# A change to a kernel

A Trainium2 kernel in raw Bass. Each change is traced through the code before it is run; then its result is given, and at the end why.

## The inputs

From the reference program:

~~~python
D_MODEL = 1024
BATCH = 1
SEQ = 512
DEPTH = 1
CHUNK = 64
N_META = 16
Q_BLOCK = 128
HEAD_DIM = 64
ROPE_DIM = HEAD_DIM // 4
ROPE_THETA = 500000.0
SB_HEADS = 8
DSA_HEADS = 8
KV_LATENT = 128
NOPE_DIM = HEAD_DIM - ROPE_DIM
IDX_HEADS = 8
IDX_DIM = 64
TOPK_MAX = 256
N_GROUPS = 4
EXP_PER_GROUP = 8
N_EXPERTS = N_GROUPS * EXP_PER_GROUP
TOP_E = 2
D_EXPERT = 512
EXPERT_BLOCK = 128
NORM_EPS = 1e-6
SB_W = SB_HEADS * HEAD_DIM
DSA_W = DSA_HEADS * HEAD_DIM
SPLITS = (SB_W, SB_W, SB_W, DSA_W, KV_LATENT, ROPE_DIM, IDX_HEADS * IDX_DIM, IDX_DIM, IDX_HEADS, D_MODEL, D_MODEL)
IN_WIDTH = 3 * SB_W + DSA_W + KV_LATENT + ROPE_DIM + IDX_HEADS * IDX_DIM + IDX_DIM + IDX_HEADS + 2 * D_MODEL
D_MIX = D_MODEL
CONV_CH = D_MIX // 2
CONV_GROUPS = 8
CONV_K = 3
N_HEADS = 8
N_KV_HEADS = 2
ATTN_WIDTH = N_HEADS * HEAD_DIM
KV_WIDTH = N_KV_HEADS * HEAD_DIM
IN_WIDTH_2 = 3 * CONV_CH + ATTN_WIDTH + 2 * KV_WIDTH
WINDOW = 128
BLOCK = 128
N_BUCKETS = 32
MAX_DISTANCE = 128
def setup_inputs(seed=0):
    out = dict(first_inputs(seed))
    for name, value in second_inputs(seed + 1).items():
        if name != "x":
            out[name + "_2"] = value
    return out
def setup_inputs(seed=0):
    import zlib
    import numpy as np
    out = dict(_drawn_inputs(seed))
    spreads = {}
    factors = {'b_group': 2.943,
     'b_router': 2.982,
     'q_norm_g_2': 4.786,
     'k_norm_g_2': 4.656,
     'sinks_2': 200.0}
    for name, (base, spread) in spreads.items():
        noise = np.random.default_rng([zlib.crc32(name.encode()), seed]).standard_normal(out[name].shape)
        drawn = base * np.exp(spread * noise) if base else spread * noise
        out[name] = jnp.asarray(drawn.astype(out[name].dtype))
    for name, factor in factors.items():
        out[name] = (out[name] * factor).astype(out[name].dtype)
    return out
~~~

## The kernel

This version passes the check below. Parts that the changes do not touch are left out, as marked.

~~~python
import numpy as np
import concourse.bass as bass
from concourse import mybir
from concourse.alu_op_type import AluOpType as ALU
from contextlib import ExitStack
from functools import partial
F32 = mybir.dt.float32
F32R = mybir.dt.float32r
U32 = mybir.dt.uint32
I32 = mybir.dt.int32
F16 = mybir.dt.float16
ACT = mybir.ActivationFunctionType
AX = mybir.AxisListType.X
# ... lines 14 to 20 left out
        self.sem, self.by, self.n, self.at, self.total = sem, by, 0, {}, None
# ... lines 22 to 40 left out
    def then_inc(self, sem, value):
        return self
# ... lines 43 to 47 left out
    def wait_ge(self, sem, value):
        if value > self.seen.get(id(sem), 0):
            self.seen[id(sem)] = value
            if not self.counting:
                self.eng.wait_ge(sem, value)
# ... lines 53 to 71 left out
        self.tensor_reduce, self.reciprocal = self.of(eng.tensor_reduce), self.of(eng.reciprocal)
# ... lines 73 to 107 left out
        self.ac = counter(name + "_act") if "ac" in has else None
        self.dv = counter(name + "_dve") if "dv" in has else None
        self.po = counter(name + "_pool") if "po" in has else None
# ... lines 111 to 120 left out
def build(nc, A, ctx):
    with nc.sbuf_tensor("arena", [128, ARENA], F32) as AR:
        pass
    PS = ctx.enter_context(nc.psum_tensor("psum", [128, 8, 512], F32))
# ... lines 125 to 131 left out
    def alias(off, words):
        if (off, words) not in names:
            with ExitStack() as before:
                if off:
                    before.enter_context(nc.sbuf_tensor(f"before_{off}_{words}", [128, off], F32))
# ... lines 137 to 141 left out
    def at(off, n):
        return AR[:, off:off + n]
    def at3(off, a, b):
        return AR[:, off:off + a * b].rearrange("p (a b) -> p a b", a=a)
    def short(off, n):
        return AR[:, off:off + n // 2].bitcast(F16)
# ... lines 148 to 152 left out
    CST = at(O_CST, C_N)
# ... lines 154 to 156 left out
    IDENT = CST[:, C_ID:C_ID + 128]
# ... lines 158 to 161 left out
    IO = CST[:, C_IOTA:C_IOTA + 128]
# ... lines 163 to 168 left out
    OW = O_WORK
# ... lines 170 to 351 left out
        dv.tensor_tensor(v[:, 1], raw, v[:, 0].bitcast(F32), ALU.subtract).then_inc(*P.dv("split", i))
    def proj_pe(pe):
        bank = [None] * 8
# ... lines 355 to 393 left out
        bank[6] = bank[7] = N1.dv["mean"]
# ... lines 395 to 407 left out
        bank[4] = bank[5] = P.dv["ckt"]
        project(17, 6, FULL, 0)
        bank[6] = bank[7] = P.dv["kk raw"]
# ... lines 411 to 417 left out
        bank[1] = P.dv["ckv", 0]
        pe.transpose(PS[0:16, 2, 0:128], CKT[:, 512:528], IDENT).then_inc(*P.pe("ckv", 1))
        bank[2] = P.dv["ckv", 1]
# ... lines 421 to 436 left out
        bank[0] = P.dv["wi"]
# ... lines 438 to 484 left out
        step[0] = 0
# ... lines 486 to 584 left out
    S = Stage(counter, "stick", "pe ac dv po")
# ... lines 586 to 642 left out
        bank = [None] * 8
# ... lines 644 to 693 left out
        ac.activation(e, e, ACT.Exp, scale=-1.0).then_inc(*S.ac())
        ac.wait_ge(*S.ac.now())
        ac.activation(e, e, ACT.Ln, bias=1.0).then_inc(*S.ac(*name))
# ... lines 697 to 720 left out
    step = [0]
    def sums(dv, count):
        for _ in range(count):
# ... lines 724 to 766 left out
        po.affine_select(out=x, in_=x, pattern=[[1, 128]], compare_op=ALU.is_gt, fill=0.0,
                         base=0, channel_multiplier=-1).then_inc(*S.po(*name))
# ... lines 769 to 807 left out
    def sparse_pe(pe):
        bank = [None] * 8
# ... lines 810 to 826 left out
        def index(n):
            nk, np_, w = keys_of(n)
            for j in range(4):
                for i in range(np_):
                    for x in range(2):
                        p0, b = 64 * x, 2 * x + i
                        claim(b)
                        ins = pe.matmul(PS[:, b, 0:w], QI[p0:p0 + 64, j, 128 * n:128 * n + 128],
                                        (KID if x else KIX)[p0:p0 + 64, i * w:i * w + w], True, True)
                        if i == np_ - 1:
                            ins.then_inc(*D.pe("index", n, 2 * j + x))
                        bank[b] = D.ac["index", n, 2 * j + x]
# ... lines 839 to 889 left out
    def sparse_ac(ac):
# ... lines 891 to 898 left out
        def index(n):
            nk, np_, w = keys_of(n)
            for h in range(8):
                b = 2 * (h % 2)
                if n or h > 1:
                    ac.wait_ge(*(D.dv["score", n, h - 2] if h > 1 else D.dv["score", n - 1, h + 6]))
                ac.wait_ge(*D.pe["index", n, h])
                ac.activation(RS[h % 2][:, 0:nk].rearrange("p (a b) -> p a b", a=np_), PS[:, b:b + np_, 0:w], ACT.Relu).then_inc(
                    *D.ac("index", n, h))
# ... lines 908 to 912 left out
        before = None
        for n in range(4):
            nk, _, _ = keys_of(n)
# ... lines 916 to 945 left out
    def sparse_dv(dv):
        def view(n, x):
            nk, np_, _ = keys_of(n)
# ... lines 949 to 961 left out
        def best(n):
            nk, _, _ = keys_of(n)
# ... lines 964 to 979 left out
        for _ in best(0):
            pass
        before = None
        for n in range(4):
            nk, np_, w = keys_of(n)
            following = iter(())
            if n < 3:
                scores(n + 1)
                following = best(n + 1)
# ... lines 989 to 1326 left out
        def own():
            dv.wait_ge(*R.dv.now())
# ... lines 1329 to 1453 left out
        po.indirect_dma_start(out=XR[g % 2], out_offset=None, in_=xu,
                              in_offset=bass.IndirectOffsetOnAxis(ap=XI[:, g:g + 1].bitcast(U32), axis=0),
                              bounds_check=T - 1, oob_is_err=False).then_inc(*d_x[g % 2]("x", g))
    def store_y(po, s, x, inc):
        po.indirect_dma_start(out=yb, out_offset=bass.IndirectOffsetOnAxis(ap=YI[:, s:s + 1].bitcast(U32), axis=0),
                              in_=YS[x], in_offset=None, bounds_check=4 * T + 127, oob_is_err=False).then_inc(*inc)
# ... lines 1460 to 1472 left out
    def place(i, kk):
# ... lines 1474 to 1735 left out
    def combine_ac(ac):
        def first(n):
# ... lines 1738 to 1758 left out
    X = XT[:, :, META:TK]
# ... lines 1760 to 1813 left out
        def own():
            dv.wait_ge(*FN.dv.now())
# ... lines 1816 to 1842 left out
    def final_dv(dv, ahead):
        def own():
            dv.wait_ge(*FN.dv.now())
        def rest(k):
# ... lines 1847 to 1863 left out
        dv.tensor_tensor(W2[:, 12:16], W2[:, 4:8], W2[:, 8:12], ALU.mult).then_inc(*FN.dv("both"))
# ... lines 1865 to 1920 left out
    def mix_pe(pe):
        final_pe(pe)
        before = [None] * 8
# ... lines 1924 to 1977 left out
        def turned(n):
            kc0, _ = width(n)
# ... lines 1980 to 1990 left out
        def values(n):
            kc0, _ = width(n)
# ... lines 1993 to 2049 left out
        before[3] = F.dv["score", 3]
# ... lines 2051 to 2058 left out
        before[0], before[1], before[2], before[6] = F.dv["mean", 3], F.dv["normed", 3], F.dv["normed", 3], F.ac["y square", 3]
# ... lines 2060 to 2077 left out
    def mix_ac(ac):
# ... lines 2079 to 2094 left out
        def exponentials(n):
            kc0, _ = width(n)
# ... lines 2097 to 2102 left out
        def turned(n):
            kc0, _ = width(n)
# ... lines 2105 to 2172 left out
    def mix_dv(dv):
        ahead = splits_dv(dv)
        def own():
            dv.wait_ge(*F.dv.now())
# ... lines 2177 to 2211 left out
        def turned(n):
            kc0, _ = width(n)
# ... lines 2214 to 2239 left out
        def split(r):
# ... lines 2241 to 2291 left out
        split(3)
# ... lines 2293 to 2301 left out
    N3, K = Stage(counter, "norm3", "pe ac dv"), Stage(counter, "keys", "pe ac dv")
    d_keys, d_xs, d_hl, d_hrest, d_xl = (dma_counter(x) for x in ("keys", "xs", "hl", "hrest", "xl"))
    H2 = at3(OW, 8, T)
    KEYS = at3(O_TEMP + 1536, 16, 128)
    xs = nc.dram_tensor("xs", [128, 8, 512], F32, kind="Internal").ap()
    hs = nc.dram_tensor("hs", [128, 8, 512], F32, kind="Internal").ap()
    DT, SMALL_T = 320, 64
# ... lines 2309 to 2311 left out
    O_QP = o
    QP = [at3(o + 2048 * i, 4, T) for i in range(2)]; o += 4096
    SS = [at3(o + 512 * i, 4, 128) for i in range(2)]; o += 1024
    TM = at3(o, 4, 128); o += 512
    assert o <= 2 * O_TEMP
# ... lines 2317 to 2323 stand in the diff
    OWN, EQ = ([[short(x + y + 1024 * i, 2048).rearrange("p (i a) -> p i a", i=16) for i in range(2)] for x in (O_QP, O_EQ)]
               for y in (0, 2048))
# ... lines 2326 to 2334 stand in the diff
    SF3 = TI[:, 0:2].rearrange("p n h k -> p (n h k)").rearrange("p (h k) -> p h k", h=16)
    EQ3 = [x.rearrange("p (h k i) -> p h k i", h=4, k=16) for x in (at(O_IT, 1024), at(O_IT + 1536 + 1024 + 128 + 512, 1024))]
    NUM3 = PI[2].rearrange("p h k -> p (h k)")
    SMX = at(o, 8); o += 8
# ... lines 2339 to 2341 left out
    PXS = at(o, 128); o += 128
    IDX = at(o, 128); o += 128
    IDXT = at(o, 64); o += 64
# ... lines 2345 to 2347 left out
    NUM2 = at(OW + 4096, 128)
    NUMF = at(OW + 4352, 128)
    PX2 = at(OW + 4224, 128)
    EQS = [short(x, 2048).rearrange("p (s g a t) -> p s g a t", s=2, g=4, t=2) for x in (OW, OW + 2048, O_IT)]
    UPW, LOW = ([short(x + 512 * y, 1024).rearrange("p (g a t) -> p g a t", g=4, t=2) for x, y in places]
# ... lines 2353 to 2359 stand in the diff
    ID16 = short(OW + 4960, 128)
    ONE16 = 32768.0
    WQ = (0, 2, 3, 1)
    Y = Stage(counter, "first products", "pe ac po")
# ... lines 2364 to 2373 left out
    d_fu = [dma_counter(f"first{i}") for i in range(5)]
# ... lines 2375 to 2383 left out
    def norm3_sums(pe, i):
        pe.wait_ge(*N3.ac["square", i])
        for n in range(4):
            first = i == 0 and n == 0
# ... lines 2388 to 2393 left out
    def keys_sp(sp):
# ... lines 2395 to 2400 left out
        for x, those in enumerate(FIRST_IN):
            if x:
                sp.wait_ge(*(Y.pe["product", 1] if x == 4 else K.pe["q", 3 if x == 3 else x - 1, 3]))
# ... lines 2404 to 2406 left out
        wait_all(sp, K)
        sp.wait_ge(*d_xs["hs"])
    def keys_pe(pe):
        def scores(c):
            i, f = c // 4, c % 4
            pe.wait_ge(*K.ac["q", i, f])
            if i:
                pe.wait_ge(*K.ac["s", c - 4])
# ... lines 2415 to 2441 left out
        for u in range(8):
# ... lines 2443 to 2445 left out
            else:
                pe.wait_ge(*K.ac["q", 3, u])
# ... lines 2448 to 2453 left out
        wait_all(pe, K)
        pe.wait_ge(*d_xs["hs"])
    def out_first(ac, u):
        ac.wait_ge(*Y.pe["product", u])
        ac.activation(FP[u], PS[:, u % 3, 0:DT], ACT.Copy).then_inc(*Y.ac("out", u))
    def keys_ac(ac):
        def scores(c):
            if c > 1:
                ac.wait_ge(*K.dv["best", c - 2])
            ac.wait_ge(*K.pe["s", c])
            ac.activation(SS[c % 2], PS[:, 4 + c % 4, :].rearrange("p (a b) -> p a b", a=4), ACT.Copy).then_inc(*K.ac("s", c))
# ... lines 2465 to 2467 left out
        def query_split(c):
            ac.wait_ge(*ring[WQ[c // 4]]["wq", c // 4])
            if c > 1:
                ac.wait_ge(*K.pe["q", (c - 2) // 4, (c - 2) % 4])
# ... lines 2472 to 2480 left out
        for k in range(8):
            ac.wait_ge(*K.dv["rows", k])
            ac.activation(H2[:, k, :], H2[:, k, :], ACT.Identity, bias=MOD[:, 24 + k:25 + k]).then_inc(*N3.ac("shift", k))
        for c in range(16):
            i, f = c // 4, c % 4
            if i > 1:
                ac.wait_ge(*K.pe["s", c - 8])
            ac.wait_ge(*K.pe["q", i, f])
            ac.activation(QP[i % 2][:, f, :], PS[:, f, :], ACT.Copy).then_inc(*K.ac("q", i, f))
# ... lines 2490 to 2497 left out
        first_split(6)
        out_first(ac, 0)
        out_first(ac, 1)
# ... lines 2501 to 2506 stand in the diff
        va, vb = SV[:, :, 2 * h, :], SV[:, :, 2 * h + 1, :]
        eng.tensor_tensor(CU[:, :, 0:16], va[:, :, 0:1].to_broadcast([128, 4, 16]), vb, ALU.add).then_inc(*inc(False))
        for a0, a1, w, c in ((1, 4, 8, 16), (4, 8, 4, 40)):
# ... lines 2510 to 2514 left out
    def keys_dv(dv):
        def own():
            dv.wait_ge(*K.dv.now())
        def sums(h):
            own()
            pair_sums(dv, h, lambda last: K.dv())
            return pairs(h)
        def pairs(h):
            return [(CU[:, n, :], CV[:, n, :], TV[:, n, h, :], TI[:, n, h, :]) for n in range(4)]
        def top16(items, *name):
            own()
            for src, _, v, _ in items:
                dv.max(v[:, 0:8], src).then_inc(*K.dv())
            own()
            for src, _, v, x in items:
                dv.max_index(x[:, 0:8].bitcast(U32), v[:, 0:8], src).then_inc(*K.dv())
            for src, tmp, v, _ in items:
                dv.match_replace(tmp, v[:, 0:8], src, -3.0e38).then_inc(*K.dv())
            own()
            for _, tmp, v, _ in items:
                dv.max(v[:, 8:16], tmp).then_inc(*K.dv())
            own()
            for k, (_, tmp, v, x) in enumerate(items):
                dv.max_index(x[:, 8:16].bitcast(U32), v[:, 8:16], tmp).then_inc(
# ... lines 2539 to 2542 left out
        dv.reciprocal(RR[:, 0:4], RW[:, 0:4]).then_inc(*N3.dv("scale"))
# ... lines 2544 to 2547 left out
        for k in range(8):
            dv.wait_ge(*Y.ac["rows", k])
            dv.scalar_tensor_tensor(query_rows(k)[:, 1], H2[:, k, :], MOD[:, 24 + k:25 + k], query_rows(k)[:, 0].bitcast(F32),
                                    ALU.add, ALU.subtract).then_inc(*K.dv("rows", k))
        for c in range(16):
            dv.wait_ge(*K.ac["s", c])
# ... lines 2554 to 2563 left out
        dv.tensor_copy(SF, SI.bitcast(U32)).then_inc(*K.dv("index"))
        wait_all(dv, K)
    def keys_po(po):
# ... lines 2567 to 2570 left out
        def first_rest(u):
            po.wait_ge(*Y.ac["upper", u])
            po.tensor_tensor(FUL[u][:, :], at(FU[u] + 1024, 1024), FUH[u][:, :].bitcast(F32), ALU.subtract).then_inc(
                *Y.po("lower", u))
        def sums(h):
            po.wait_ge(*K.dv["best", 2 * h + 1])
# ... lines 2577 to 2590 left out
        wait_all(po, K)
        po.wait_ge(*d_xs["hs"])
    G = Stage(counter, "gather", "pe ac dv po")
# ... lines 2594 to 2596 left out
    FB = 3 * RING
# ... lines 2598 to 2615 left out
    assert o <= O_IT
# ... lines 2617 to 2620 left out
    H2T2 = at(o, 1024); o += 1024
    QUARTER_OF = [0, 0, 1, 1, 2, 2, 3, 3, 0, 0, 0, 0, 0, 0]
    ROWS_OF = [at(x, 1024) for x in [o, o + 1024] + rows]
    H2S = at3(FB + 8 * DT, 8, 512 - DT)
    assert FB + 8 * DT + 8 * (512 - DT) == O_TEMP
    assert o + 2048 <= 52624
    LEAD = 2
    QUADS_OF = (32, 32, 16)
# ... lines 2629 to 2636 stand in the diff
    def tile_of(q4):
        return min(q4 // 32, 2)
    def g_of(x):
# ... lines 2640 to 2643 left out
    OCTS = QUADS // 2
    def codes_of(n):
        return PS[:, 6, 128:384] if n == 1 else PS[:, 7, 0:256]
    def low_by_scalar(o8):
        return 2 if o8 % 2 else 0
    def turned16(n):
        there = PS[:, 6, 256:512] if n == 1 else PS[:, 7, 0:256]
        return there.bitcast(F16).rearrange("p (s t) -> p s t", s=4)
    def of_oct(o8):
        m = tile_of(2 * o8)
        t0 = 8 * o8 - 128 * m
        return m, turned16(m)[:, :, t0:t0 + 8].rearrange("p s (g t) -> p s g t", g=4)
    PARTS = ((0, 0), (0, 4), (1, 0), (1, 4))
    IPARTS = ((0, 0), (0, 8), (1, 0), (1, 8))
    def own_indices(s, h):
# ... lines 2659 to 2684 stand in the diff
            for x4 in range(QUADS_OF[m]):
                q4 = FIRST[m] + x4
                o8, b = q4 // 2, q4 % 6
# ... lines 2688 to 2691 left out
                if q4 > 5:
                    pe.wait_ge(*G.ac["g", q4 - 6])
                for x in range(4):
                    t = 4 * (q4 % 2) + x
                    for part in (UPW, LOW):
# ... lines 2697 to 2704 stand in the diff
        def own(n):
            if n:
                ac.wait_ge(*Y.pe["product", 7])
            if n == 2:
                ac.wait_ge(*G.po["own", 1, 1, 8])
            for s, i in IPARTS:
                ac.activation(OWN[n > 0][s][:, i:i + 8].rearrange("p i (h k) -> p i h k", h=8),
                              SF[:, n].rearrange("p (h s) i -> p s i h", s=2)[:, s, i:i + 8].unsqueeze(3).to_broadcast([128, 8, 8, 16]),
                              ACT.Copy).then_inc(*G.ac("own", n, s, i))
        def codes(n):
# ... lines 2715 to 2723 stand in the diff
            i = o8 % NB
            ac.wait_ge(*G.dv["first8", o8])
            low = low_by_scalar(o8)
            for x in range(2):
                ac.activation(UPW[i][:, 3, :, x], EQS[i][:, 0, 3, :, x], ACT.Copy, scale=WSC[:, 0, o8, x:x + 1]).then_inc(
                    *(G.ac("hot", o8) if x and not low else G.ac()))
# ... lines 2730 to 2744 stand in the diff
            weighted(o8)
        for m in range(3):
            for x4 in range(QUADS_OF[m]):
                q4 = FIRST[m] + x4
                if q4 % 2 == 0 and q4 // 2 + LEAD < OCTS:
                    weighted(q4 // 2 + LEAD)
                x, y4 = q4 // 16, q4 % 16
# ... lines 2752 to 2754 left out
                ac.wait_ge(*G.pe["g", q4])
                ac.activation(g_of(x)[:, :, 4 * y4:4 * y4 + 4, :], PS[:, q4 % 6, :].rearrange("p (x a r) -> p a x r", x=4, r=4),
                              ACT.Copy, scale=1.0 / ONE16).then_inc(*G.ac("g", q4))
                if q4 == EARLY_SPLIT:
                    split_act(ac, 0)
                n, step = chosen_in(q4)
                if step == EXPS:
# ... lines 2762 to 2866 stand in the diff
                dv.tensor_copy(IDXT.bitcast(U32), PS[:, 7, 448:512]).then_inc(*G.dv())
            o0 = t0 // 8
# ... lines 2869 to 2875 stand in the diff
            if o8 >= NB:
                dv.wait_ge(*G.pe["g", 2 * (o8 - NB) + 1])
            for s in range(2):
                dv.tensor_tensor(EQS[i][:, s], IO2.rearrange("p (a t) -> p a t", t=2).unsqueeze(1).to_broadcast([128, 4, 128, 2]),
                                 there[:, s].unsqueeze(2).to_broadcast([128, 4, 128, 2]), ALU.is_equal).then_inc(
                    *(G.dv("eq8", o8) if s else G.dv("first8", o8)))
        def weighted(o8):
            i, (m, there) = o8 % NB, of_oct(o8)
            dv.wait_ge(*G.dv["first8", o8])
            dv.tensor_tensor(UPW[i][:, 0:3], EQS[i][:, 0, 0:3], there[:, 2, 0:3].unsqueeze(2).to_broadcast([128, 3, 128, 2]),
# ... lines 2886 to 2894 stand in the diff
        for m in range(3):
            for x4 in range(QUADS_OF[m]):
                q4 = FIRST[m] + x4
                o8 = q4 // 2 + LEAD
                if q4 % 2 == 0 and o8 < OCTS:
                    equal(o8)
# ... lines 2901 to 2909 stand in the diff
            po.wait_ge(*G.ac["own", n, s, i])
            eq = EQ[n > 0][s][:, i:i + 8, :]
            po.tensor_tensor(eq, eq, OWN[n > 0][s][:, i:i + 8, :], ALU.mult).then_inc(*G.po("own", n, s, i))
# ... lines 2913 to 2920 left out
        for m in range(3):
            for x4 in range(QUADS_OF[m]):
                q4 = FIRST[m] + x4
                if q4 % 2 == 0 and q4 // 2 + LEAD < OCTS:
                    weighted(q4 // 2 + LEAD)
# ... lines 2926 to 2933 stand in the diff
                if q4 == EARLY_SPLIT + 2:
                    po.wait_ge(*E.ac["split", 0])
                    po.tensor_tensor(SPL[0][:, 1024:2048], at(RAW[0], 1024), SPL[0][:, 0:1024].bitcast(F32), ALU.subtract).then_inc(
                        *G.po("split"))
    E = Stage(counter, "dense", "pe ac dv")
# ... lines 2939 to 2944 left out
    FEW, REST, ROUNDS = SMALL_T, 128, 32
    DOTS, FEW_DOTS, SUMS = {}, {}, {}
    for k in range(FEW):
        FEW_DOTS.setdefault(3 + 52 * k // FEW, []).append(k)
# ... lines 2949 to 2951 left out
    WEIGHTS = {56: "few", 146: "rest"}
    ROUND = {63 + 175 * r // 31: r for r in range(ROUNDS)}
    FOLD = {240: "few", 244: "rest"}
    ROWS_IN_TURN = []
    for j in range(len(UNITS)):
        ROWS_IN_TURN += [("few dot", k, 0) for k in FEW_DOTS.get(j, [])]
# ... lines 2958 to 2974 left out
    def dense_sp(sp):
# ... lines 2976 to 2982 left out
        sp.dma_start(out=H2S, in_=hs[:, :, DT:512]).then_inc(*d_hrest("rest"))
# ... lines 2984 to 2987 left out
        sp.wait_ge(*G.dv["px2"])
        sp.wait_ge(*G.dv["idx", 2])
# ... lines 2990 to 3021 left out
        for c in range(6, len(UNITS) // 2):
            if c == 40:
                sp.wait_ge(*E.dv["idx", 3])
# ... lines 3025 to 3027 left out
        sp.wait_ge(*E.dv["fold", "rest", 7])
        sp.wait_ge(*E.dv["fold", "few", 7])
# ... lines 3030 to 3040 left out
    def dense_po(po):
        wait_all(po, G)
        po.wait_ge(*d_small.end())
        for i, (kind, k, c) in enumerate(ROWS_IN_TURN):
# ... lines 3045 to 3053 left out
            if i >= len(ROWS_OF):
                was, before, _ = ROWS_IN_TURN[i - len(ROWS_OF)]
                po.wait_ge(*(E.pe["round", before] if was == "round" else E.dv[was, before]))
            if (kind, k) == ("dot", 0):
                po.wait_ge(*E.dv["idx", 3])
            if kind == "dot":
                src, column = A["u_rows"], IDX[:, k:k + 1]
            elif kind == "few dot":
                src, column = A["u_rows"], IDX2[:, k:k + 1]
            elif kind == "sum":
                src, column = A["v_rows"], IDX[:, k:k + 1]
            else:
                src, column = A["v_rows"], IDXT[:, 32 * c + k:32 * c + k + 1]
            po.indirect_dma_start(out=ROWS_OF[i % len(ROWS_OF)], out_offset=None, in_=src,
                                  in_offset=bass.IndirectOffsetOnAxis(ap=column.bitcast(U32), axis=0)).then_inc(
                *d_rows[i % len(ROWS_OF)]("row", i))
    def dense_pe(pe):
        def gather_round(r):
# ... lines 3072 to 3075 left out
                for c in range(2):
                    p = 64 * half + 32 * c
                    ins = pe.matmul(PS[p:p + 32, 6, :], W32[r % 4][:, c, :],
                                    rows_of("round", r, c)[0][:, 512 * half:512 * half + 512], r == 0, r == ROUNDS - 1)
# ... lines 3080 to 3092 stand in the diff
            for c in range(2):
                p = 64 * c
                ins = pe.matmul(PS[p:p + 64, 6, 0:64], Z2[p:p + 64, :], IDENT[p:p + 64, p:p + 64], True, True)
            ins.then_inc(*E.pe("wt"))
        def fold_few():
            pe.wait_ge(*E.ac["few sum"])
            for k in range(4):
                ins = pe.transpose(PS[:, 6, 128 * k:128 * k + 128], H2T2[:, 128 * k:128 * k + 128], IDENT)
            ins.then_inc(*E.pe("fold", "few"))
        def fold_rest():
            pe.wait_ge(*E.dv["sum", REST - 1])
            pe.wait_ge(*E.dv["fold", "few", 7])
            pe.wait_ge(*E.ac["gelu", 127])
            for k in range(8):
                ins = pe.transpose(PS[:, 6 + k // 4, 128 * (k % 4):128 * (k % 4) + 128], H2T[:, 128 * k:128 * k + 128], IDENT)
            ins.then_inc(*E.pe("fold", "rest"))
# ... lines 3109 to 3121 left out
        def turn(n):
            pe.wait_ge(*E.ac["turned", n])
            pe.wait_ge(*E.dv["turned", n])
            for k in range(8):
                rows = TURNED_ROWS[n][:, 128 * k:128 * k + 128]
                if n < 2:
                    ins = pe.transpose(PS[:, 2 * n + k // 4, 128 * (k % 4):128 * (k % 4) + 128], rows, IDENT)
# ... lines 3129 to 3140 stand in the diff
                rows_of_hidden("rest")
            if x > 8 and kind == "u":
                pe.wait_ge(*(E.ac["gelu", x - 1] if x > 9 else E.ac["rows"]))
# ... lines 3144 to 3155 left out
            if WEIGHTS.get(j - 2) == "few":
# ... lines 3157 to 3159 left out
            if j in FOLD:
                (fold_rest if FOLD[j] == "rest" else fold_few)()
        for n in (0, 2, 1):
            for x in TAIL:
                pe.wait_ge(*E.dv["split", unit("v", x)])
# ... lines 3165 to 3171 left out
    def split_act(ac, j):
# ... lines 3173 to 3179 left out
        ac.activation(SPL[j % 5][:, 0:1024], at(RAW[(j // 2) % 3] + 1024 * (j % 2), 1024), ACT.Copy).then_inc(*E.ac("split", j))
    def dense_ac(ac):
        def split(j):
# ... lines 3183 to 3193 left out
        for j, (kind, x) in enumerate(UNITS):
# ... lines 3195 to 3210 left out
            if j in WEIGHTS:
                few = WEIGHTS[j] == "few"
# ... lines 3213 to 3222 left out
    def dense_dv(dv):
        def split(j):
# ... lines 3225 to 3249 left out
        def choice():
            def own():
                dv.wait_ge(*E.dv.now())
            ti = TI[:, 3].bitcast(U32)
            weights = PXS.rearrange("p (h k) -> p h k", h=8)
# ... lines 3255 to 3269 left out
            dv.scalar_tensor_tensor(PI[0], PI[2], -48.0, PI[0], ALU.add, ALU.max).then_inc(*E.dv())
            own()
            dv.tensor_scalar(PI[1], PI[0], 8.0, 8.0, ALU.mult, ALU.add).then_inc(*E.dv())
            dv.tensor_scalar(PI[3], PI[0], 4.0, 24.0, ALU.mult, ALU.add).then_inc(*E.dv())
            yield
            own()
            dv.scalar_tensor_tensor(PI[1], PI[0], 16.0, PI[1], ALU.mult, ALU.min).then_inc(*E.dv())
            own()
            dv.scalar_tensor_tensor(PI[3], PI[0], 48.0, PI[3], ALU.add, ALU.min).then_inc(*E.dv())
            yield
            own()
            dv.tensor_tensor(PI[1], PI[1], PI[3], ALU.min).then_inc(*E.dv())
            own()
            dv.tensor_tensor(PI[1], PI[2], PI[1], ALU.subtract).then_inc(*E.dv())
            yield
            dv.tensor_reduce(SMX, weights, AX, ALU.add).then_inc(*E.dv())
            own()
            dv.reciprocal(SMX, SMX).then_inc(*E.dv())
            own()
            dv.tensor_tensor(weights, weights, SMX.unsqueeze(2).to_broadcast([128, 8, 16]), ALU.mult).then_inc(*E.dv())
            yield
            for i, (s, h) in enumerate(PARTS):
                eq = EQ3[i % 2]
# ... lines 3293 to 3297 left out
                dv.tensor_tensor(eq, eq, own_indices(s, h), ALU.mult).then_inc(*E.dv())
                yield
                own()
                dv.tensor_reduce(IAB[s].rearrange("p (h k) -> p h k", h=8)[:, h:h + 4], eq, AX, ALU.add).then_inc(*E.dv())
                yield
# ... lines 3303 to 3305 left out
            dv.tensor_copy(IDX.bitcast(U32), NUM3).then_inc(*E.dv("idx", 3))
            yield
# ... lines 3308 to 3312 left out
        split(1)
# ... lines 3314 to 3317 left out
        split(2)
# ... lines 3319 to 3323 left out
        third = choice()
        for j, (kind, x) in enumerate(UNITS):
            if j + AHEAD < len(UNITS):
# ... lines 3327 to 3336 stand in the diff
                if x == 4:
                    weigh(8)
                lower(x + 4, gated(x + 4))
            for k in FEW_DOTS.get(j, []):
                row, there = rows_of("few dot", k, 0)
                dv.wait_ge(*E.ac["few rows"])
                dv.wait_ge(*there)
                dv.tensor_tensor_reduce(row, row, H2T2, 1.0, 0.0, ALU.mult, ALU.add, Z2[:, k:k + 1]).then_inc(*E.dv("few dot", k))
# ... lines 3345 to 3349 left out
            for k in SUMS.get(j, []):
# ... lines 3351 to 3355 left out
                else:
                    dv.wait_ge(*E.dv["w", "rest"])
                    dv.tensor_scalar(H2T, row, ZS[:, 0:1], None, ALU.mult).then_inc(*E.dv("sum", 0))
            if j in WEIGHTS:
                dv.wait_ge(*E.ac["z", WEIGHTS[j]])
                if WEIGHTS[j] == "few":
                    dv.wait_ge(*d_small.end())
                    dv.tensor_tensor(Z2, Z2, PXS2, ALU.mult).then_inc(*E.dv("w", "few"))
                else:
                    dv.tensor_tensor(ZS, ZS, PXS, ALU.mult).then_inc(*E.dv("w", "rest"))
            if WEIGHTS.get(j - 2) == "few":
                dv.wait_ge(*E.pe["wt"])
                dv.tensor_copy(WT, PS[:, 6, 0:64]).then_inc(*E.dv("wt"))
                dv.tensor_tensor(BOTH, IDENT[:, 0:64], IDENT[:, 64:128], ALU.add).then_inc(*E.dv("both"))
# ... lines 3370 to 3377 left out
            if j in FOLD:
                few = FOLD[j] == "few"
                dv.wait_ge(*d_xl["x"])
                dv.wait_ge(*E.pe["fold", FOLD[j]])
                for k in range(8):
                    c = 128 * (k % 4)
                    src = PS[:, 6, c + 64 * (k // 4):c + 64 * (k // 4) + 64] if few else PS[:, 6 + k // 4, c:c + 128]
                    dst = X[:, k, DT:DT + FEW] if few else X[:, k, DT + FEW:T]
                    dv.scalar_tensor_tensor(dst, src, MOD[:, 40 + k:41 + k], dst, ALU.mult, ALU.add).then_inc(
# ... lines 3387 to 3390 left out
        def folded(n):
            dv.wait_ge(*E.pe["turned", n])
            for k in range(8):
                if n == 2:
                    src, dst = PS[:, 4, 64 * k:64 * k + 64], X[:, k, 256:DT]
                else:
                    src, dst = PS[:, 2 * n + k // 4, 128 * (k % 4):128 * (k % 4) + 128], X[:, k, 128 * n:128 * n + 128]
# ... lines 3398 to 3533 left out
~~~

## The check

Each version is built for the chip and then run in the instruction-level simulator with its race detector on. The run must end, and the outputs must be finite and agree with the reference within bounds. A version can fail by a data race, a semaphore race, a deadlock, NaN or inf, wrong values, a read of memory that it has not written, or a refusal by the build. The simulator fills memory that was never written with NaN and refuses most reads of bytes that still belong to an earlier tile. The race detector takes semaphore waits and drains, with what follows from them, as order. Queue order serves between TensorE's matmuls and transposes, except in the row-tile case below; on another engine it does not order a compute instruction's write after an earlier compute instruction's read, whatever the distance. It also counts as data races, when nothing orders them, two engines on one PSUM bank and 32-partition quadrant, reads included; two matmuls from different row tiles of one tiling mode into one bank and quadrant; and two Pool instructions in which different Q7 cores both read or both write the same 16 partitions, the cores being counted from each operand's start partition. A wait on an engine's compute instruction covers its earlier compute instructions. Most reads of SBUF or PSUM bytes last written under another tensor's name are refused, padding included.

## Change 1, to the kernel above

~~~diff
--- before.py
+++ after.py
@@ -2317,7 +2317,7 @@
     o = 2 * O_TEMP
     SV = at(o, 1024).rearrange("p (n h k) -> p n h k", n=4, h=16); o += 1024
     SI = at(o, 1024).rearrange("p (n h k) -> p n h k", n=4, h=16); o += 1024
-    SF = short(o, 1024).rearrange("p (n h k) -> p n h k", n=4, h=16); o += 1024
+    SF = short(o + 512, 1024).rearrange("p (n h k) -> p n h k", n=4, h=16); o += 1024
     CU, CV = at3(o, 4, 64), at3(o + 256, 4, 64); o += 512
     O_EQ = o
     o += 4096
@@ -2326,9 +2326,10 @@
     O_IT = o
     o += 1536
     TV, TI = (at(o + 512 * i, 512).rearrange("p (n h k) -> p n h k", n=4, h=8) for i in range(2)); o += 1024
-    PX = at3(o, 8, 16); o += 128
+    O_TV = o - 1024
+    o += 128
     PI = [at3(o + 128 * i, 8, 16) for i in range(4)]
-    PH = [short(o + x, 128) for x in (0, 64, 256, 320)]; o += 512
+    PH = [short(o + 192 * i, 384) for i in range(2)]; o += 512
     O_NA = o; o += 1024
     O_IAB = o
     IAB = [at(o + 128 * i, 128) for i in range(2)]; o += 256
@@ -2353,7 +2354,11 @@
                 for places in (((OW + 1024, 0), (OW + 3072, 0), (O_IT + 1024, 0)), ((OW + 1024, 1), (OW + 3072, 1), (O_NA, 0))))
     IO2 = short(O_NA + 512, 256)
     IAB16 = [short(OW + 5024 + 64 * i, 128) for i in range(2)]
-    WHL = [short(O_IAB + 64 * i, 128) for i in range(2)]
+    WHL = [short(O_TV + 192 * i, 384) for i in range(2)]
+    RANK, CAP_AT = (short(O_IT + 192 * i, 384) for i in range(2))
+    EIGHTHS, QUARTERS = (at(O_IT + 384 + 384 * i, 384).bitcast(U32) for i in range(2))
+    PX = at3(O_IT + 1152, 24, 16)
+    SUMS24 = at(O_NA, 24)
     IOR = short(O_IAB + 128, 128).rearrange("p (i a) -> p i a", i=16)
     WSC = at(OW + 4480, 160).rearrange("p (s o x) -> p s o x", s=2, x=2)
     PARTS16 = short(OW + 4640, 2 * DT).rearrange("p (s t) -> p s t", s=2)
@@ -2501,6 +2506,13 @@
         first_split(7)
         out_first(ac, 2)
         out_first(ac, 3)
+        ac.activation(IO2.rearrange("p (a t) -> p a t", t=2), IO.unsqueeze(2).to_broadcast([128, 128, 2]), ACT.Copy).then_inc(*G.ac())
+        ac.activation(IOR, IO[:, 0:16].unsqueeze(2).to_broadcast([128, 16, 8]), ACT.Copy).then_inc(*G.ac())
+        ac.activation(ID16, IDENT, ACT.Copy).then_inc(*G.ac("identity"))
+        out_first(ac, 4)
+        out_first(ac, 5)
+        out_first(ac, 6)
+        out_first(ac, 7)
         wait_all(ac, K)
         ac.wait_ge(*d_xs["hs"])
     def pair_sums(eng, h, inc):
@@ -2629,8 +2641,9 @@
     FIRST = (0, 32, 64, 80)
     QUADS = 80
     CHOICE = {1: 0, 2: 32}
-    EARLY_SPLIT, GELU_AT, H_AT = 54, 34, 50
-    EXPS, PICK, OWN_AT, SUM, TURN = 0, (9, 10, 11, 12), 4, 16, 18
+    EARLY_SPLIT, GELU_AT, H_AT = 14, 34, (22, 26, 50, 55)
+    EXPS, PICK, OWN_AT, SUM, CODES, TURN = 0, (9, 10, 11, 12), 4, (13, 14, 15, 16), 17, 20
+    NUMBER, THERE = 19, 22
     def chosen_in(q4):
         n = max(n for n in CHOICE if CHOICE[n] <= q4)
         return n, q4 - CHOICE[n]
@@ -2659,26 +2672,30 @@
         v = SF3.rearrange("p (h s) k -> p h s k", s=2)
         return v[:, h:h + 4, s, :].unsqueeze(2).to_broadcast([128, 4, 16, 16])
     def gather_pe(pe):
-        def codes(n):
+        def codes(n, part):
+            s, i0 = IPARTS[part]
             pe.wait_ge(*G.ac["identity"])
-            for s in range(2):
-                for i in range(16):
-                    pe.wait_ge(*(G.po if n else G.dv)["own", n, s, i - i % 8])
-                    ins = pe.matmul(codes_of(n)[:, 128 * s:128 * s + 128], ID16, EQ[n > 0][s][:, i, :], i == 0, i == 15)
-            ins.then_inc(*G.pe("codes", n))
+            if n and part == 0:
+                pe.wait_ge(*G.dv["eq", n, 1, 8])
+            pe.wait_ge(*(G.po if n else G.dv)["own", n, s, i0])
+            for i in range(i0, i0 + 8):
+                ins = pe.matmul(codes_of(n)[:, 128 * s:128 * s + 128], ID16, EQ[n > 0][s][:, i, :], i == 0, i == 15)
+            if part == 3:
+                ins.then_inc(*G.pe("codes", n))
         def turn(n):
             pe.wait_ge(*G.ac["codes", n])
-            pe.wait_ge(*G.dv["split", n])
+            pe.wait_ge(*G.dv["split"])
             if n == 2:
                 pe.wait_ge(*G.dv["number", n])
             if n:
                 pe.wait_ge(*G.dv["it", n - 1])
             for s in range(4):
-                ins = pe.transpose(turned16(n)[:, s, :], (IAB16 + WHL)[s], ID16)
+                ins = pe.transpose(turned16(n)[:, s, :], (IAB16 + [x[:, 128 * n:128 * n + 128] for x in WHL])[s], ID16)
             if n == 2:
                 ins = pe.transpose(PS[:, 7, 384:512], NUMF, IDENT)
             ins.then_inc(*G.pe("turn", n))
-        codes(0)
+        for part in range(4):
+            codes(0, part)
         turn(0)
         pe.wait_ge(*Y.ac["out", 7])
         for m in range(3):
@@ -2697,8 +2714,8 @@
                         ins = pe.matmul(PS[:, b, 128 * x:128 * x + 128], EQS[i][:, 1, t // 2, :, t % 2], part[i][:, t // 2, :, t % 2], part is UPW, part is LOW)
                 ins.then_inc(*G.pe("g", q4))
                 n, step = chosen_in(q4)
-                if step == SUM:
-                    codes(n)
+                if step in SUM:
+                    codes(n, SUM.index(step))
                 if step == TURN:
                     turn(n)
     def gather_ac(ac):
@@ -2715,9 +2732,10 @@
             ac.wait_ge(*G.pe["codes", n])
             ac.activation(short(OW + 5024, 256), codes_of(n), ACT.Copy).then_inc(*G.ac("codes", n))
         def exps(n):
-            ac.wait_ge(*G.dv["px", n])
-            ac.activation(PX, PX, ACT.Exp).then_inc(*G.ac("px", n))
-            if n == 2:
+            if n == 0:
+                ac.wait_ge(*G.dv["px"])
+                ac.activation(PX, PX, ACT.Exp).then_inc(*G.ac("px"))
+            elif n == 2:
                 ac.wait_ge(*G.dv["pxs"])
                 ac.activation(PXS, PXS, ACT.Exp).then_inc(*G.ac("pxs"))
         def weighted(o8):
@@ -2730,15 +2748,7 @@
             for x in range(low):
                 ac.activation(LOW[i][:, 3, :, x], EQS[i][:, 0, 3, :, x], ACT.Copy, scale=WSC[:, 1, o8, x:x + 1]).then_inc(
                     *(G.ac("hot", o8) if x else G.ac()))
-        ac.activation(IO2.rearrange("p (a t) -> p a t", t=2), IO.unsqueeze(2).to_broadcast([128, 128, 2]), ACT.Copy).then_inc(*G.ac())
-        ac.activation(IOR, IO[:, 0:16].unsqueeze(2).to_broadcast([128, 16, 8]), ACT.Copy).then_inc(*G.ac())
-        ac.activation(ID16, IDENT, ACT.Copy).then_inc(*G.ac("identity"))
-        out_first(ac, 4)
-        out_first(ac, 5)
-        ac.wait_ge(*K.dv["index"])
         own(0)
-        out_first(ac, 6)
-        out_first(ac, 7)
         exps(0)
         codes(0)
         for o8 in range(LEAD):
@@ -2762,105 +2772,79 @@
                     exps(n)
                 if step == OWN_AT:
                     own(n)
-                if step == SUM + 1:
+                if step == CODES:
                     codes(n)
                 if 0 <= q4 - GELU_AT < 8:
                     u = q4 - GELU_AT
                     ac.activation(FP[u], FP[u], ACT.Gelu_apprx_tanh).then_inc(*E.ac("gelu", u))
-                if 0 <= q4 - H_AT < 4:
-                    y = q4 - H_AT
+                if q4 in H_AT:
+                    y = H_AT.index(q4)
                     ac.wait_ge(*d_hl["h"])
-                    ac.wait_ge(*G.pe["codes", 2])
+                    if y > 1:
+                        ac.wait_ge(*G.pe["codes", 2])
                     ac.activation(hs_parts(y)[:, 0], H2R[:, 2 * y:2 * y + 2, :], ACT.Copy).then_inc(*G.ac("h", y))
     def gather_dv(dv):
         io = PS[:, 6, 0:16]
         def own():
             dv.wait_ge(*G.dv.now())
-        def pairs(n):
-            for s, i in IPARTS:
+        def pairs(n, *those):
+            for s, i in those:
                 eq, mine = EQ[n > 0][s][:, i:i + 8, :], OWN[n > 0][s][:, i:i + 8, :]
                 own()
                 dv.wait_ge(*G.ac["identity"])
                 if n:
-                    dv.tensor_tensor(eq, PH[s].unsqueeze(1).to_broadcast([128, 8, 128]), io[:, i:i + 8].unsqueeze(2).to_broadcast([128, 8, 128]),
+                    dv.tensor_tensor(eq, PH[s][:, 128 * n:128 * n + 128].unsqueeze(1).to_broadcast([128, 8, 128]), io[:, i:i + 8].unsqueeze(2).to_broadcast([128, 8, 128]),
                                      ALU.is_equal).then_inc(*G.dv("eq", n, s, i))
-                    yield
                 else:
                     dv.tensor_tensor(eq.rearrange("p i (b a) -> p i b a", a=8),
-                                     PH[s].rearrange("p (b a) -> p b a", a=8).unsqueeze(1).to_broadcast([128, 8, 16, 8]),
+                                     PH[s][:, 0:128].rearrange("p (b a) -> p b a", a=8).unsqueeze(1).to_broadcast([128, 8, 16, 8]),
                                      IOR[:, i:i + 8].unsqueeze(2).to_broadcast([128, 8, 16, 8]), ALU.is_equal).then_inc(*G.dv())
                     dv.wait_ge(*G.ac["own", n, s, i])
                     own()
                     dv.tensor_tensor(eq, eq, mine, ALU.mult).then_inc(*G.dv("own", n, s, i))
-        def choice(n):
-            if n == 2:
-                own()
-                dv.tensor_tensor(PXS.rearrange("p (h k) -> p h k", h=8), TV[:, 3], TV[:, 3, :, 0:1].to_broadcast([128, 8, 16]),
-                                 ALU.subtract).then_inc(*G.dv("pxs"))
-                dv.tensor_copy(SF3, SF[:, 3]).then_inc(*G.dv())
-            ti = TI[:, n].rearrange("p h k -> p (h k)").bitcast(U32)
-            eighths, quarters = (PI[k].rearrange("p h k -> p (h k)").bitcast(U32) for k in (3, 1))
-            first, second, place, bound = PH
-            own()
-            dv.tensor_tensor(PX, TV[:, n], TV[:, n, :, 0:1].to_broadcast([128, 8, 16]), ALU.subtract).then_inc(*G.dv("px", n))
-            own()
-            dv.tensor_scalar(eighths, ti, 3, None, ALU.logical_shift_right).then_inc(*G.dv())
-            dv.tensor_scalar(quarters, ti, 2, None, ALU.logical_shift_right).then_inc(*G.dv())
-            yield
-            own()
-            dv.tensor_copy(first, eighths).then_inc(*G.dv())
-            dv.tensor_copy(second, quarters).then_inc(*G.dv())
-            dv.tensor_copy(place, ti).then_inc(*G.dv())
-            yield
+        def places():
+            best = TV[:, 0:3].rearrange("p n h k -> p (n h) k")
+            ti = TI[:, 0:3].rearrange("p n h k -> p (n h k)").bitcast(U32)
+            first, second = PH
+            own()
+            dv.tensor_tensor(PX, best, best[:, :, 0:1].to_broadcast([128, 24, 16]), ALU.subtract).then_inc(*G.dv("px"))
+            dv.tensor_scalar(EIGHTHS, ti, 3, None, ALU.logical_shift_right).then_inc(*G.dv())
+            dv.tensor_scalar(QUARTERS, ti, 2, None, ALU.logical_shift_right).then_inc(*G.dv())
+            dv.tensor_copy(RANK, ti).then_inc(*G.dv())
+            own()
+            dv.tensor_copy(first, EIGHTHS).then_inc(*G.dv())
+            dv.tensor_copy(second, QUARTERS).then_inc(*G.dv())
             own()
             dv.tensor_scalar(first, first, -1.0, 0.0, ALU.add, ALU.max).then_inc(*G.dv())
             own()
             dv.scalar_tensor_tensor(first, second, -6.0, first, ALU.add, ALU.max).then_inc(*G.dv())
-            yield
-            own()
-            dv.scalar_tensor_tensor(first, place, -48.0, first, ALU.add, ALU.max).then_inc(*G.dv())
+            own()
+            dv.scalar_tensor_tensor(first, RANK, -48.0, first, ALU.add, ALU.max).then_inc(*G.dv())
             own()
             dv.tensor_scalar(second, first, 8.0, 8.0, ALU.mult, ALU.add).then_inc(*G.dv())
-            dv.tensor_scalar(bound, first, 4.0, 24.0, ALU.mult, ALU.add).then_inc(*G.dv())
-            yield
+            dv.tensor_scalar(CAP_AT, first, 4.0, 24.0, ALU.mult, ALU.add).then_inc(*G.dv())
             own()
             dv.scalar_tensor_tensor(second, first, 16.0, second, ALU.mult, ALU.min).then_inc(*G.dv())
-            own()
-            dv.scalar_tensor_tensor(bound, first, 48.0, bound, ALU.add, ALU.min).then_inc(*G.dv())
-            yield
-            own()
-            dv.tensor_tensor(second, second, bound, ALU.min).then_inc(*G.dv())
-            own()
-            dv.tensor_tensor(second, place, second, ALU.subtract).then_inc(*G.dv())
-            yield
-            if n == 0:
-                yield from pairs(n)
-            dv.wait_ge(*G.ac["px", n])
-            own()
-            dv.tensor_reduce(SMX, PX, AX, ALU.add).then_inc(*G.dv())
-            own()
-            dv.reciprocal(SMX, SMX).then_inc(*G.dv())
-            yield
-            own()
-            dv.tensor_tensor(PX, PX, SMX.unsqueeze(2).to_broadcast([128, 8, 16]), ALU.mult).then_inc(*G.dv())
-            yield
+            dv.scalar_tensor_tensor(CAP_AT, first, 48.0, CAP_AT, ALU.add, ALU.min).then_inc(*G.dv())
+            own()
+            dv.tensor_tensor(second, second, CAP_AT, ALU.min).then_inc(*G.dv())
+            own()
+            dv.tensor_tensor(second, RANK, second, ALU.subtract).then_inc(*G.dv())
+        def weights():
+            dv.wait_ge(*G.ac["px"])
+            own()
+            dv.tensor_reduce(SUMS24, PX, AX, ALU.add).then_inc(*G.dv())
+            own()
+            dv.reciprocal(SUMS24, SUMS24).then_inc(*G.dv())
+            own()
+            dv.tensor_tensor(PX, PX, SUMS24.unsqueeze(2).to_broadcast([128, 24, 16]), ALU.mult).then_inc(*G.dv())
             flat = PX.rearrange("p h k -> p (h k)")
             own()
             dv.tensor_scalar(WHL[0], flat, ONE16, None, ALU.mult).then_inc(*G.dv())
             own()
-            dv.scalar_tensor_tensor(WHL[1], flat, ONE16, WHL[0], ALU.mult, ALU.subtract).then_inc(*G.dv("split", n))
-            yield
-            if n:
-                yield from pairs(n)
-                for _ in range(5):
-                    yield
-            if n == 2:
-                dv.wait_ge(*G.ac["codes", n])
-                dv.scalar_tensor_tensor(NUMF, IAB16[0], 128.0, IAB16[1], ALU.mult, ALU.add).then_inc(*G.dv("number", n))
-                own()
-                dv.tensor_copy(NUM2.bitcast(U32), NUMF).then_inc(*G.dv("idx", n))
-                dv.tensor_copy(PX2, PX.rearrange("p h k -> p (h k)")).then_inc(*G.dv("px2"))
-            yield
+            dv.scalar_tensor_tensor(WHL[1], flat, ONE16, WHL[0], ALU.mult, ALU.subtract).then_inc(*G.dv("split"))
+            dv.tensor_copy(PX2, flat[:, 256:384]).then_inc(*G.dv("px2"))
+        def turned_in(n):
             dv.wait_ge(*G.pe["turn", n])
             t0, w = 128 * n, 4 * QUADS_OF[n]
             if n == 2:
@@ -2869,7 +2853,16 @@
             dv.tensor_copy(WSC[:, :, o0:o0 + w // 8, :], turned16(n)[:, 2:4, 0:w].rearrange("p s (o x) -> p s o x", x=8)[:, :, :, 6:8]).then_inc(
                 *G.dv())
             dv.tensor_copy(PARTS16[:, :, t0:t0 + w], turned16(n)[:, 2:4, 0:w]).then_inc(*G.dv("it", n))
-            yield
+        def last_tile():
+            own()
+            dv.tensor_tensor(PXS.rearrange("p (h k) -> p h k", h=8), TV[:, 3], TV[:, 3, :, 0:1].to_broadcast([128, 8, 16]),
+                             ALU.subtract).then_inc(*G.dv("pxs"))
+            dv.tensor_copy(SF3, SF[:, 3]).then_inc(*G.dv())
+        def number():
+            dv.wait_ge(*G.ac["codes", 2])
+            dv.scalar_tensor_tensor(NUMF, IAB16[0], 128.0, IAB16[1], ALU.mult, ALU.add).then_inc(*G.dv("number", 2))
+            own()
+            dv.tensor_copy(NUM2.bitcast(U32), NUMF).then_inc(*G.dv("idx", 2))
         def equal(o8):
             i, (m, there) = o8 % NB, of_oct(o8)
             dv.wait_ge(*G.dv["it", m])
@@ -2886,9 +2879,11 @@
                              ALU.mult).then_inc(*G.dv("hot", o8))
         dv.wait_ge(*K.ac["s", 14])
         dv.tensor_copy(io, IO[:, 0:16]).then_inc(*G.dv())
-        for _ in choice(0):
-            pass
         dv.wait_ge(*G.ac["identity"])
+        places()
+        pairs(0, *IPARTS)
+        weights()
+        turned_in(0)
         equal(0)
         equal(1)
         weighted(0)
@@ -2901,9 +2896,14 @@
                 if q4 % 2 == 0 and o8 <= OCTS:
                     weighted(o8 - 1)
                 n, step = chosen_in(q4)
-                if step == 0:
-                    following = choice(n)
-                next(following, None)
+                if (n, step) == (2, 0):
+                    last_tile()
+                if step in PICK:
+                    pairs(n, IPARTS[PICK.index(step)])
+                if (n, step) == (2, NUMBER):
+                    number()
+                if step == THERE:
+                    turned_in(n)
     def gather_po(po):
         def pick(n, s, i):
             po.wait_ge(*G.dv["eq", n, s, i])
@@ -2926,8 +2926,8 @@
                 n, step = chosen_in(q4)
                 if step in PICK:
                     pick(n, *IPARTS[PICK.index(step)])
-                if 0 <= q4 - H_AT - 1 < 4:
-                    y = q4 - H_AT - 1
+                if q4 - 1 in H_AT:
+                    y = H_AT.index(q4 - 1)
                     hv = hs_parts(y)
                     po.wait_ge(*G.ac["h", y])
                     po.tensor_tensor(hv[:, 1], H2R[:, 2 * y:2 * y + 2, :], hv[:, 0].bitcast(F32), ALU.subtract).then_inc(*G.po("h", y))
@@ -3080,13 +3080,17 @@
             ins.then_inc(*E.pe("round", r))
         def rows_of_hidden(name):
             if name == "few":
-                pe.wait_ge(*E.dv["twice"])
+                pe.wait_ge(*d_hrest["rest"])
                 pe.wait_ge(*E.ac["gelu", 8])
             else:
                 pe.wait_ge(*E.ac["few rows"])
             for k in range(8):
-                src = H2T2[:, 128 * k:128 * k + 128] if name == "few" else H2S[:, k, FEW:FEW + 128]
-                ins = pe.transpose(PS[:, 6 + k // 4, 128 * (k % 4):128 * (k % 4) + 128], src, IDENT)
+                c = 128 * (k % 4)
+                if name == "few":
+                    for p in (0, 64):
+                        ins = pe.matmul(PS[p:p + 64, 6 + k // 4, c:c + 128], H2S[:, k, 0:FEW], IDENT, True, True)
+                else:
+                    ins = pe.transpose(PS[:, 6 + k // 4, c:c + 128], H2S[:, k, FEW:FEW + 128], IDENT)
             ins.then_inc(*E.pe("few rows" if name == "few" else "rows"))
         def few_weights():
             pe.wait_ge(*E.dv["w", "few"])
@@ -3129,12 +3133,13 @@
                 else:
                     ins = pe.matmul(PS[:, 4, 64 * k:64 * k + 64], rows, BOTH, True, True)
             ins.then_inc(*E.pe("turned", n))
-        pe.wait_ge(*G.ac["g", QUADS - 2])
         pe.wait_ge(*G.po["h", 3])
         pe.wait_ge(*G.po["split"])
         for j, (kind, x) in enumerate(LOOP):
             if j:
                 pe.wait_ge(*E.dv["split", j])
+            if j == 1:
+                pe.wait_ge(*G.ac["g", QUADS - 2])
             if j == 2:
                 rows_of_hidden("few")
             elif j == 4:
@@ -3327,10 +3332,6 @@
                 split(j + AHEAD)
             if 6 <= j < 48 and 5 * j // 8 > 5 * (j - 1) // 8:
                 next(third, None)
-            if j == 0:
-                dv.wait_ge(*d_hrest["rest"])
-                dv.tensor_copy(H2T2.rearrange("p (k c t) -> p k c t", k=8, c=2),
-                               H2S[:, :, 0:FEW].unsqueeze(2).to_broadcast([128, 8, 2, FEW])).then_inc(*E.dv("twice"))
             if kind == "u" and x > 8:
                 weigh(x)
             elif kind == "v" and x < 124:
~~~

### Trace

1. Hunks in order.
- SF moves to the upper 512 words of its 1024-word slot.
- The old PX slot becomes a hole with `O_TV` recorded. PH becomes two 192-word f16 rows of 384.
- WHL goes over `O_TV`. RANK, CAP_AT, EIGHTHS, QUARTERS and PX go in `O_IT`, SUMS24 at `O_NA`.
- keys_ac takes the IO2, IOR and ID16 writes and `out_first` 4 to 7.
- Constants: EARLY_SPLIT 54 to 14, H_AT a tuple, SUM four steps, CODES 17, NUMBER 19, TURN 20, THERE 22.
- gather_pe: codes in four parts; turn waits one "split".
- gather_ac: one exp for three tiles; the wait on `K.dv["index"]` is dropped.
- gather_dv: places, weights, turned_in, last_tile and number replace the generator.
- gather_po: H_AT lookup.
- dense_pe: the "few" rows by matmul from H2S; the wait on `G.ac["g", 78]` moves to j == 1.
- dense_dv: the "twice" copy is removed.

2. Space in O_IT. RANK is 0..192, CAP_AT 192..384, EIGHTHS 384..768, QUARTERS 768..1152, PX 1152..1536 (24 x 16 = 384). That fits the 1536 words exactly. WHL is `O_TV` 0..384, precisely TV[:, 0:3]; TV[:, 3] starts at 384 and survives for `last_tile`. PH is 0..384 of the 512 PI words. SF3 is TI[:, 0:2], `O_TV`+512..768, clear of WHL.

3. EQS[2] covers O_IT 0..1024, UPW[2] 1024..1536, LOW[2] O_NA 0..512. Can they overwrite PX or SUMS24 while live? They are first used at o8 = 2, in `equal(2)` at q4 = 0. It waits on `G.dv["it", m]`, issued after `weights()`, and a wait covers earlier DVE instructions, the px2 copy included. ScalarE's `weighted` waits on `first8`, later still. No conflict.

4. places() by hand. EIGHTHS, QUARTERS and RANK are written, `own()`, then first and second are copied, and `own()` precedes each dependent step. After the copies, two neighbours lack a wait: `tensor_scalar(second, first...)` with `tensor_scalar(CAP_AT, first...)`, and the pair of stt on second and CAP_AT. Neither of a pair touches the other's output. In weights(), WHL[0] overwrites TV, last read by the PX subtract; several `own()` stand between. The arithmetic is the former one, 24 rows wide.

5. Start-up cycle? ScalarE runs `own(0)` without a gather-DVE wait, then `exps(0)` waits on "px". DVE issues px first, then pairs(0) waits on `G.ac["own", 0, s, i]`, then weights waits on `G.ac["px"]`. PE's codes(0, part) waits on the DVE products; ScalarE's codes follows; turn(0) waits on "codes" and "split"; DVE's `turned_in(0)` waits on turn. The chain is acyclic.

6. Does dropping `K.dv["index"]` unorder own(0)'s read of SF? gather_ac now follows keys_ac's `wait_all(ac, K)`; the "index" copy is the last DVE instruction shown before `wait_all(dv, K)`. wait_all's body is left out; taken by its name it covers all K counters.

7. out_first 4 to 7 before that wait: each waits on `Y.pe["product", u]`, and all eight ScalarE splits precede them. keys_dv's visible waits on ScalarE are on earlier instructions. No cycle shows. The places of FP and FU are left out, so new early writes (IO2, IOR, ID16, PX2, O_IT) cannot be compared with FU; `if n: ac.wait_ge(*Y.pe["product", 7])` shows only that something before product 7 matters to O_EQ.

8. Middle trips, n = 1. DVE writes eq at q4 9..12, Pool multiplies at 9..12, PE's parts run at 13..16. Part 0 waits on `G.dv["eq", n, 1, 8]`: DVE reads io from bank 6 and codes_of(1) is in bank 6, so the wait removes a PSUM collision. ScalarE codes at 17, turn at 20, turned_in at 22; `it, 1` is first needed by equal(16) at q4 = 28. DVE at q4 needs at most g of q4 - 1, so it never needs a later PE trip than its partners reach.

9. The accumulation now stays open across g matmuls. Those go to banks 0..5, codes to 6 or 7. By the Trainium skill's PSUM page a first_mm clears only its own bank and quadrants, so partial sums survive. s = 1 opens in the same bank only after s = 0 closed with i == 15.

10. n = 2. Pairs at q4 41..44 overwrite EQ[1]; PE's read of codes(1) is covered because `turned_in(1)` waited on turn 1, issued after codes 1 on PE. OWN[1] is guarded by `G.po["own", 1, 1, 8]`. number(2) at q4 51 waits on ScalarE codes (49); PE's turn at 52 waits on number; turned_in at 54; equal(32) at 60. IAB16 reuse by codes(1) is behind PE's later matmuls. io in bank 6 columns 0..16 is untouched by codes (128..384) and turn (256..512), so it is still valid.

11. Early split: ScalarE writes SPL[0] at q4 14, Pool at 16 after `E.ac["split", 0]`. SPL, RAW and the load's gate are left out. own(2) and last_tile read SF at 36 and 32, which fits SF's move. H parts 0 and 1 now run without the codes 2 wait; 2 and 3 at q4 50 and 55 keep it, after part 3 at 48. hs_parts is left out too.

12. "few" rows: stationary H2S[:, k, 0:64] is 128 x 64, moving IDENT 128 x 128, output 64 x 128 at partitions 0 and 64: legal column tiles, one row tile, whole quadrants. Both halves get the transposed rows as the doubled copy gave. PE waits itself on `d_hrest["rest"]`, so the data has landed. Did "twice" also order PE behind the gather's DVE reads of banks 6 and 7? Yes, and `E.dv["split", j]` at j = 1, 2 in dense_dv replaces it.

13. Moved wait: does j = 0 write a bank that ScalarE still drains? PE at q4 79 has waited only through g 73, so banks 2 to 5 (g 74..77) could be busy. The line `pe.wait_ge(*E.ac["gelu", 8])` before banks 6 and 7 are written, the x = 9 wait on `E.ac["rows"]`, and fold_rest's wait on gelu 127 all point to u products in bank 6 or 7, not 0..5. The unit's own lines are left out. Bank 7's last gather readers are DVE comparisons and weights behind the final quads.

14. Weighing: no visible line fails. The riskiest new access is PX, RANK and SUMS24 laid over EQS[2], UPW[2] and LOW[2], closed by `dv.wait_ge(*G.dv["it", m])`. If something does fail, a race from an early write (O_IT against FU, or j = 0 against g) is the likeliest, with a stalled RAW load next. The forecast is a pass.

Verdict before the run: it passes the check (chance of passing: 73 in 100).

### Result

The version passed the check. It also gave the right result on a Trainium2 chip.

## Why change 1 passed

A near version failed with a data race:

~~~text
PsumBankConflict: PSUM bank conflict (core 0): PE WRITE(psum) and the earlier DVE READ(psum) both use PSUM bank 6, partitions 0-31, and nothing orders them: the earlier instruction is DVE instruction #1534 and engine PE is only synchronized with DVE instructions through #1533.
Prior Instruction I-19654 : DVE TensorTensor wait:S[gather_dve]>=56 out=[dt.float16@arena_set+77824:[[106400, 128], [1, 1024]]] in=[dt.float16@arena_set+86400:[[106400, 128], [0, 8], [1, 128]], dt.float32@psum_set+3080:[[4096, 128], [1, 8], [0, 128]]] op=AluOpType.is_equal  update:S[gather_dve]++1
[cut]
~~~

From that version to this one:

~~~diff
--- before.py
+++ after.py
@@ -2676,4 +2676,6 @@
             s, i0 = IPARTS[part]
             pe.wait_ge(*G.ac["identity"])
+            if n and part == 0:
+                pe.wait_ge(*G.dv["eq", n, 1, 8])
             pe.wait_ge(*(G.po if n else G.dv)["own", n, s, i0])
             for i in range(i0, i0 + 8):
~~~

The tightest place is PSUM bank 6. DVE reads `io = PS[:, 6, 0:16]` in every `pairs(1, ...)`, and `codes_of(1)` makes PE write columns 128:384 of the same bank. The deciding rule is in the task's check and the Trainium skill's PSUM page: two engines on one bank and quadrant must be ordered, even at disjoint columns.

Part 0 now runs at q4 = 13. Its Pool wait, `own` (1, 0, 0), reaches back only to DVE's first comparison; three more read bank 6 at q4 10, 11 and 12. The new wait on `G.dv["eq", n, 1, 8]` names the last of them and covers all four.

Without it, the message shows DVE reading float32 offset 3080 = 6·512 + 8, the i = 8 columns. The output and `PH` offsets fit only s = 0, n = 1, so the read is the comparison at q4 = 10. PE's write is likely part 0's matmul. PE's sync through #1533 is likely `hot` of oct 6, issued just before; that PE wait is left out.

Earlier, codes(1) ran at step 16, where the wait for oct 8's weights, issued by DVE at q4 = 14, likely covered all four comparisons.

The trace in hindsight. The forecast was right. Step 8 decided it: it put the pairs at q4 9 to 12, the parts at 13 to 16, io and `codes_of(1)` both in bank 6, and named the added wait as what "removes a PSUM collision". The near version confirms this.

Step 13's list of banks is short: with a wait only through g 73, banks 0 and 1 (g 78 and 79) could be busy as well.

Steps 6, 7, 11, 12 and 13 leaned on left-out lines: the body of wait_all, the places of FU and FP, the load gate of RAW, the body of the dense split, and the unit's banks. In the simulator the pass settles these doubts for this schedule, including the moved wait on `G.ac["g", QUADS - 2]` and the early split at q4 14.

To carry over. When an accumulation is split and started earlier, list every other engine's reads in its PSUM bank, disjoint columns included, and check that the first matmul waits on the last of them, not only on the producer of its own operand.
